# A change to a kernel

A Trainium2 kernel in Tile. Each change is traced through the code before it is run; then its result is given, and at the end why.

## The inputs

From the reference program:

~~~python
D_MODEL = 1024
BATCH = 1
SEQ = 256
DEPTH = 2
GRID_W = 64
CTX_LEN = 256
N_MIXERS = 4
Q_BLOCK = 128
ROPE_THETA = 10000.0
NORM_EPS = 1e-6
CONV_WIDTH = 31
CONV_PAD = CONV_WIDTH // 2
GQA_HEADS = 16
GQA_KV_HEADS = 4
GQA_GROUP = GQA_HEADS // GQA_KV_HEADS
GQA_HEAD_DIM = D_MODEL // GQA_HEADS
POOL_WINDOWS = (2, 4, 8, 16)
POOL_GROUP = D_MODEL // len(POOL_WINDOWS)
MLA_HEADS = 16
MLA_NOPE = 64
MLA_ROPE = 32
MLA_V = 64
MLA_QK = MLA_NOPE + MLA_ROPE
MLA_Q_LORA = 768
MLA_KV_LORA = 256
D_FF = 4 * D_MODEL
N_CONV = (DEPTH + 3) // N_MIXERS
N_GQA = (DEPTH + 2) // N_MIXERS
N_POOL = (DEPTH + 1) // N_MIXERS
N_MLA = DEPTH // N_MIXERS
MEM_LEN = 256
EPS = 1e-6
N_NORMS = 8
D_FF_2 = 2816
RW_HEADS = 8
RW_HEAD_DIM = 64
RW_WIDTH = RW_HEADS * RW_HEAD_DIM
RW_DECAY_RANK = 64
RW_AAA_RANK = 64
RW_GATE_RANK = 128
RW_LN_EPS = 64e-5
RW_SIZES = (RW_WIDTH, RW_WIDTH, RW_WIDTH, RW_DECAY_RANK, RW_AAA_RANK, RW_GATE_RANK)
RT_HEADS = 4
RT_KEY_DIM = 128
RT_VAL_DIM = 128
def setup_inputs(seed=0):
    out = dict(first_inputs(seed))
    for name, value in second_inputs(seed + 1).items():
        if name != "x":
            out[name + "_2"] = value
    return out
def setup_inputs(seed=0):
    import zlib
    import numpy as np
    out = dict(_drawn_inputs(seed))
    spreads = {}
    factors = {'conv_b_dw': 3.282,
     'conv_ln_b': 5.32,
     'gqa_q_norm': 8.0,
     'gqa_k_norm': 8.0,
     'rw_ln_g_2': 4.845,
     'rw_ln_b_2': 4.373,
     'rt_gn_g_2': 3.887,
     'rt_gn_b_2': 3.958,
     'dsa_q_norm_g_2': 6.167,
     'dsa_kv_norm_g_2': 8.0,
     'sc_conv_b_2': 48.675}
    for name, (base, spread) in spreads.items():
        noise = np.random.default_rng([zlib.crc32(name.encode()), seed]).standard_normal(out[name].shape)
        drawn = base * np.exp(spread * noise) if base else spread * noise
        out[name] = __import__('jax').numpy.asarray(drawn.astype(out[name].dtype))
    for name, factor in factors.items():
        out[name] = (out[name] * factor).astype(out[name].dtype)
    return out
~~~

## The kernel

This version passes the check below. Parts that the changes do not touch are left out, as marked.

~~~python
from contextlib import ExitStack
import numpy as np
import concourse.bass as bass
import concourse.tile as tile
from concourse import mybir
from concourse._compat import with_exitstack
F32 = mybir.dt.float32
F32R = mybir.dt.float32r
I32 = mybir.dt.int32
AF = mybir.ActivationFunctionType
ALU = mybir.AluOpType
AX = mybir.AxisListType
PSUM = bass.MemoryType.PSUM
P = 128
D = 1024
KT = 8
T = 256
N_RAW, N_HL, AHEAD = 5, 4, 3
RAW = ("w_mod", "kvd", "rw_w", "dsa")
STORE_A = (24, 46)
STORE_B = (50, 34)
STORE_C = (56, 36)
PE_TAPS = 5
COLS = {}
def _col(name, n):
    COLS[name] = (sum(v[1] for v in COLS.values()), n)
# ... lines 27 to 33 left out
NCOL = sum(v[1] for v in COLS.values())
EV_ORDER = (4, 5, 6, 7, 0, 1, 2, 3, 8, 9, 10, 11)
RT_ORDER = (14, 15, 18, 19, 16, 17, 20, 21, 22, 23, 24, 25)
OD_ORDER = (4, 8, 12, 5, 9, 13, 6, 10, 14, 7, 11, 15)
class Stack:
    def __init__(s, ctx, tc, I, out):
        s.tc, s.nc, s.I, s.out, s.ctx = tc, tc.nc, I, out, ctx
        e = ctx.enter_context
        s.cst = e(tc.tile_pool(name="cst", bufs=1))
        s.sm = e(tc.tile_pool(name="sm", bufs=6))
        s.raw = e(tc.tile_pool(name="raw", bufs=N_RAW))
        s.wh = e(tc.tile_pool(name="wh", bufs=N_HL))
        s.wl = e(tc.tile_pool(name="wl", bufs=N_HL))
        s.acc = e(tc.tile_pool(name="acc", bufs=4, space=PSUM))
        s.mp = e(tc.tile_pool(name="mp", bufs=4, space=PSUM))
        nc = s.nc
        s.cols = s.cst.tile([P, NCOL], F32, name="cols")
        nc.sync.dma_start(s.cols, I["cols"])
        s.cA = s.cst.tile([P, 256], F32, name="cA")
# ... lines 53 to 55 left out
        s.ones = s.cst.tile([P, P], F32, name="ones")
        nc.vector.memset(s.ones, 1.0)
        s.todo, s.ready, s.used, s.asked = s.plan(), {}, 0, 0
    def col(s, name, i=0, n=1):
        o = COLS[name][0]
        return s.cols[:, o + i:o + i + n]
    def u(s, name, dt=F32):
        return s.up.tile([P, T], dt, name=name, tag="u")
    def w(s, name, dt=F32):
        return s.wp.tile([P, 512], dt, name=name, tag="w")
    def t(s, name, n=T):
        return s.u(name)[:, :n] if n <= T else s.w(name)[:, :n]
    def pair(s, name, wide=False):
        if not wide:
            return s.u(name, F32R), s.u(name, F32R)
        a = s.w(name, F32R).rearrange("p (j t) -> p j t", j=2)
        return a[:, 0], a[:, 1]
    def store(s, sizes):
        c = ExitStack()
        s.up = c.enter_context(s.tc.tile_pool(name="up", bufs=sizes[0]))
        s.wp = c.enter_context(s.tc.tile_pool(name="wp", bufs=sizes[1]))
        return c
    def tt(s, o, a, b, op):
        s.nc.vector.tensor_tensor(o, a, b, op)
    def stt(s, o, a, sc, b, op0, op1):
        s.nc.vector.scalar_tensor_tensor(o, a, sc, b, op0, op1)
    def ts(s, o, a, s1, s2, op0, op1=None):
        if op1 is None:
            s.nc.vector.tensor_scalar(o, a, s1, None, op0)
        else:
            s.nc.vector.tensor_scalar(o, a, s1, s2, op0, op1)
    def act(s, o, a, f, **k):
        s.nc.scalar.activation(o, a, f, **k)
    def split(s, h, l, x):
        s.nc.scalar.copy(h, x)
        s.tt(l, x, h.bitcast(F32), ALU.subtract)
    def later_load(s, dst, src):
        with s.tc.issue_after(s.last.ins):
            s.nc.sync.dma_start(dst, src)
    def tr(s, out, a):
        s.nc.tensor.transpose(out, a, s.ident[:a.shape[0], :a.shape[0]])
# ... lines 97 to 128 left out
    def request(s, key):
        nc = s.nc
        name, i, k0 = key
        raw = s.raw.tile([P, 1024], F32, name="raw")
# ... lines 133 to 138 left out
        h = s.wh.tile([P, 1024], F32R, name="wh")
        l = s.wl.tile([P, 1024], F32R, name="wl")
        s.split(h[:, :n], l[:, :n], raw[:, :n])
        return h[:, :n], l[:, :n]
    def weight(s, *key):
        i = s.used
        assert s.todo[i] == key, (s.todo[i], key)
        s.used += 1
        while s.asked < min(len(s.todo), i + 1 + AHEAD):
            s.ready[s.asked] = s.request(s.todo[s.asked])
            s.asked += 1
        return s.ready.pop(i)
    def keep(s, *key):
        raw = s.weight(*key)
        o = []
        for c in range(0, raw.shape[1], 512):
            h, l = s.w("kp", F32R), s.w("kp", F32R)
            s.split(h, l, raw[:, c:c + 512])
            o.append((h, l))
        return o
    def mm3(s, ps, ah, al, bh, bl, start, stop):
        nc = s.nc
        nc.tensor.matmul(ps, ah, bh, start=start, stop=False)
        nc.tensor.matmul(ps, ah, bl, start=False, stop=False)
        nc.tensor.matmul(ps, al, bh, start=False, stop=stop)
    def acc_ps(s, n=512):
        return s.acc.tile([P, 512], F32, name="accp", tag="accp")[:, :n]
    def mps(s, n=512):
        return s.mp.tile([P, 512], F32, name="mpp", tag="mpp")[:, :n]
    def linear(s, jobs, X, n, evac, kmaj=0, cols=P):
        K = len(X)
# ... lines 170 to 182 left out
    def linear_tok(s, jobs, X, toks, evac):
        for name, i in jobs:
            hl = [s.weight(name, i, k0) for k0 in (0, 1)]
            for t in range(toks):
                ps = s.acc_ps(T)
                tok = slice(t * P, t * P + P)
                for k in range(8):
                    w = slice(k % 4 * T, k % 4 * T + T)
                    h, l = hl[k // 4]
                    s.mm3(ps, X[k][0][:, tok], X[k][1][:, tok], h[:, w], l[:, w], k == 0, k == 7)
                evac(i, t, ps)
    def rsqrt(s, v, shape, iters=3):
        y = s.sm.tile(shape, F32, name="nry")
        s.ts(y.bitcast(I32), v.bitcast(I32), -0.5, float(0x5F3759DF), ALU.mult, ALU.add)
        for _ in range(iters):
            a = s.sm.tile(shape, F32, name="nra")
            s.tt(a, y, y, ALU.mult)
            b = s.sm.tile(shape, F32, name="nrb")
            s.stt(b, a, -0.5, v, ALU.mult, ALU.mult)
            y2 = s.sm.tile(shape, F32, name="nry")
            s.stt(y2, b, 1.5, y, ALU.add, ALU.mult)
            y = y2
        return y
    def tok_rstd(s, parts, n, div, eps):
# ... lines 207 to 213 left out
        ss = s.sm.tile([P, nt], F32, name="ss")
        s.nc.vector.tensor_reduce(ss, ps.rearrange("p (t f) -> p t f", t=nt), AX.X, ALU.add)
        v = s.sm.tile([P, nt], F32, name="nv")
        s.ts(v, ss, 1.0 / div, eps, ALU.mult, ALU.add)
        return s.rsqrt(v, [P, nt])
    def bcast(s, y, n, mul=None):
        nt = n // P
        rx = s.t("rx", n)
        rv = rx.rearrange("p (t f) -> p t f", t=nt)
        yb = y.unsqueeze(2).to_broadcast([P, nt, P])
        if mul is None:
            s.nc.vector.tensor_copy(rv, yb)
# ... lines 226 to 231 left out
    def head_bcast(s, y, nt):
        rx = s.t("rx", nt * P)
        s.nc.vector.tensor_copy(rx.rearrange("p (t h f) -> p t h f", t=nt, h=2),
                                y.unsqueeze(3).to_broadcast([P, nt, 2, 64]))
        ps = s.mps(nt * P)
        for i in range(nt):
            s.tr(ps[:, i * P:(i + 1) * P], rx[:, i * P:(i + 1) * P])
        return ps
    def head_sums(s, f, n, st):
        sq = s.t("sq", n)
        s.act(sq, f, AF.Square)
        ps = s.mps(n)
        for i in range(n // P):
            s.tr(ps[:, i * P:(i + 1) * P], sq[:, i * P:(i + 1) * P])
        s.nc.vector.tensor_reduce(st, ps.rearrange("p (t h f) -> p t h f", h=2, f=64), AX.X, ALU.add)
    class SqSum:
        def __init__(q, s, n, total=KT, apart=True):
            q.s, q.n, q.i, q.total, q.apart, q.acc, q.last = s, n, 0, total, apart, None, None
# ... lines 250 to 264 left out
        def parts(q):
            return [q.acc] + ([q.last] if q.last is not None else [])
    def rms(s, x, n=T, eps=1e-6):
        q = s.SqSum(s, n, apart=n <= T)
        for k in range(KT):
            q.add(*x(k))
        return s.tok_rstd(q.parts(), n, float(D), eps)
    def prep(s, x, gname, g0, wide=False):
        X = []
        for k in range(KT):
            g = s.col(gname, g0 + k)
            h, l = s.pair("xp", wide)
            s.nc.scalar.mul(h, x(k), g)
            s.stt(l, x(k), g, h.bitcast(F32), ALU.mult, ALU.subtract)
            X.append((h, l))
        return X
    def mod_setup(s):
        s.csil = s.cst.tile([P, 8, 32], F32, name="csil")
        s.nc.vector.memset(s.csil, 0.0)
        s.act(s.csil[:, :, 0:2], s.col("c", 0, 16).rearrange("p (v k) -> p k v", v=2), AF.Silu)
        s.mod = [s.cst.tile([P, 48, 2], F32, name=f"mod{i}") for i in range(2)]
    def mod_chunk(s, layer, c):
# ... lines 287 to 298 left out
        su = s.sm.tile([P, 2, 2], F32, name="msum")
        nc.vector.tensor_reduce(su, pt.rearrange("p (h j v) -> p h v j", h=2, j=4)[:, :, 0:2, :], AX.X, ALU.add)
        b = s.col("b_mod", layer * 48 + 2 * c, 2).unsqueeze(2).to_broadcast([P, 2, 2])
        s.tt(s.mod[layer][:, 2 * c:2 * c + 2, :], su, b, ALU.add)
    def mod_gain(s, layer, part, gname):
        g = s.cst.tile([P, 8, 2], F32, name=f"G{layer}_{part}")
        b = s.col(gname, layer * 8, 8).unsqueeze(2).to_broadcast([P, 8, 2])
        s.stt(g, s.mod[layer][:, part * 8:part * 8 + 8, :], 1.0, b, ALU.add, ALU.mult)
        return g
    def norm_mod(s, layer, gain, shift_part, nv, joint=True):
# ... lines 309 to 311 left out
        X = [[] for _ in range(nv)]
        for k in range(KT):
            a = s.t("nm", n)
            for v in range(nv):
# ... lines 316 to 319 left out
                if not joint:
                    X[v].append(s.split_new(a[:, sl], T))
            if joint:
                X[0].append(s.split_new(a, n))
        return X[0] if joint else X
    def split_new(s, x, n, wide=False):
        if n == T:
            h, l = s.pair("sp", wide)
        else:
            h, l = s.w("sp", F32R), s.w("sp", F32R)
        s.split(h, l, x)
        return h, l
    def res_mod(s, layer, part, nv):
        def evac(m, ps):
            for v in range(nv):
                x = s.xs[v][m]
                s.stt(x, ps[:, v * T:v * T + T], s.mod[layer][:, part * 8 + m, v:v + 1], x,
                      ALU.mult, ALU.add)
        return evac
    def mlp(s, layer, X, nv, after=None):
        n = nv * T
        for q in range(4):
            H = [None] * 8
            def ev(m, ps):
                r = s.t("nm", n)
                s.act(r, ps, AF.Relu)
                s.tt(r, r, r, ALU.mult)
                H[m % 8] = s.split_new(r, n, True)
                if after is not None:
                    after(m)
# ... lines 350 to 359 left out
    def mem_setup(s):
        mt = [s.w("mem") for _ in range(4)]
        for j in range(4):
            s.nc.sync.dma_start(mt[j].rearrange("p (k t) -> p k t", k=2), s.I["mem"][:, 2 * j:2 * j + 2])
        mk = lambda k: mt[k // 2][:, k % 2 * T:k % 2 * T + T]
        s.memX = s.prep(mk, "mem_g", 0, True)
        s.mem_y = s.cst.tile([P, 2], F32, name="mem_y")
        s.nc.vector.tensor_copy(s.mem_y, s.rms(lambda k: [mk(k)]))
        s.mem_r = s.u("mem_r")
        s.nc.vector.tensor_copy(s.mem_r, s.bcast(s.mem_y, T))
    def mem_kv(s, l):
        def evk(m, ps):
            kv = s.u("mkv")
            s.tt(kv, ps, s.mem_r, ALU.mult)
            s.nc.sync.dma_start(s.kvd[l, 0][:, m * T:m * T + T], kv)
        s.linear([(f"xa_wk{l}", m) for m in range(4)], s.memX, T, evk)
        def evv(c, t, ps):
            kv = s.u("mkv")
            s.ts(kv, ps, s.mem_y[:, t:t + 1], None, ALU.mult)
            o = t * 512 + c * 256
            s.nc.sync.dma_start(s.kvd[l, 1][:, o:o + 256], kv)
        s.linear_tok([(f"xa_wv{l}", c) for c in range(2)], s.memX, 2, evv)
    def conv_layer(s, fill):
        nc = s.nc
        with s.tc.tile_pool(name="cu", bufs=2) as cu:
            g1 = s.mod_gain(0, 1, "norm1_g")
            X = s.norm_mod(0, g1, 0, 2)
            cv = []
            mean = None
            for j in range(8):
                ps = {}
                if True:
                    def keep_ps(i, p):
                        ps[i // 8] = p
# ... lines 394 to 396 left out
                    u = cu.tile([P, 2, 286], F32, name="u")
# ... lines 398 to 414 left out
                    s.tt(of, of, cp, ALU.add)
                    cv.append(of)
                    if mean is None:
                        mean = s.mps(512)
# ... lines 419 to 426 left out
            Z = []
            for j in range(8):
# ... lines 429 to 431 left out
                s.act(b, a, AF.Silu, scale=s.col("ln_g", j), bias=s.col("ln_b", j))
                Z.append(s.split_new(b, 512))
            s.linear([("pw2", m) for m in range(8)], Z, 512, s.res_mod(0, 2, 2), kmaj=3)
    def softmax(s, sp, n, scale, scale_ap=None):
        nc = s.nc
        mx = s.sm.tile([P, 1], F32, name="mx")
        nc.vector.tensor_reduce(mx, sp, AX.X, ALU.max)
        nb = s.sm.tile([P, 1], F32, name="nb")
# ... lines 440 to 444 left out
        sm = s.sm.tile([P, 1], F32, name="sme")
        s.act(e, sp, AF.Exp, scale=scale if scale_ap is None else scale_ap, bias=nb, accum_out=sm)
        ri = s.sm.tile([P, 1], F32, name="ri")
# ... lines 448 to 450 left out
    def probs_T(s, pr, n, ph, pl, tok):
        nk = n // P
        pt = s.mps(n)
        for j in range(nk):
            s.tr(pt[:, j * P:(j + 1) * P], pr[:, j * P:(j + 1) * P])
        pv = pt.rearrange("p (k q) -> p k q", k=nk)
        for j in range(0, nk, 2):
            w = min(2, nk - j)
            s.split(ph[j // 2][:, :w, tok], pl[j // 2][:, :w, tok], pv[:, j:j + w])
    def probs_tiles(s, n):
        return [[s.w("pt", F32R).rearrange("p (k t) -> p k t", k=2) for _ in range(n)] for _ in range(2)]
    def staged(s, units):
        live = []
        units = iter(units)
        more = True
        while more or live:
            u = next(units, None) if more else None
            more = u is not None
            if more:
                live.append(u)
            for g in reversed(list(live)):
                try:
                    next(g)
                except StopIteration:
                    live.remove(g)
    def rotate(s, f, o, rope):
        sh = s.u("rsh")
        s.nc.vector.stream_shuffle(sh, f, [(i + 16) % 32 for i in range(32)])
        a = s.u("ra")
        s.tt(a, f, rope[:, 0:T], ALU.mult)
        b = s.u("rb")
        s.tt(b, sh, rope[:, T:2 * T], ALU.mult)
        s.tt(o, a, b, ALU.add)
    def gqa_layer(s):
# ... lines 485 to 488 left out
        X, XC = s.norm_mod(1, gain, 0, 2, joint=False)
        with s.tc.tile_pool(name="gqa", bufs=1) as gp:
            kst = gp.tile([P, 2, 4, 2], F32, name="kst")
            kf = []
            for m in range(2):
                h, l = s.weight("w_qkv", 8 + m, 0)
                ps = s.acc_ps(512)
                for v, x in enumerate((X, XC)):
                    for k in range(8):
                        w = slice(k * P, k * P + P)
                        s.mm3(ps[:, v * T:v * T + T], h[:, w], l[:, w], x[k][0], x[k][1], k == 0, k == 7)
                kf.append(s.w("kf"))
                nc.scalar.copy(kf[m], ps)
                s.head_sums(kf[m], 512, kst[:, m])
            kv_ = s.sm.tile([P, 16], F32, name="kv_")
            s.ts(kv_, kst.rearrange("p a b c -> p (a b c)"), 1.0 / 64, 1e-6, ALU.mult, ALU.add)
            ky = s.rsqrt(kv_, [P, 16]).rearrange("p (m t h) -> p m t h", t=4, m=2)
            V = [[s.w("gv", F32R).rearrange("p (t f) -> p t f", t=2) for _ in range(2)] for _ in range(2)]
# ... lines 507 to 516 left out
            K = []
            for m in range(2):
# ... lines 519 to 521 left out
                s.rotate(kn[:, :T], kn[:, :T], rope)
                K.append(s.split_new(kn, 512))
            qring = []
            for i in range(2):
                q = [s.w("qz", F32R).rearrange("p (a t) -> p a t", a=2) for _ in range(2)]
                for z in q:
                    nc.gpsimd.memset(z.bitcast(F32), 0.0)
                qring.append(q)
            qst = gp.tile([P, 8, 2, 2], F32, name="qst")
            qsc = gp.tile([P, 8, 2, 2], F32, name="qsc")
            O = [None] * 8
            qz = {}
            def evq(m, ps):
                s.head_sums(ps, T, qst[:, m])
                v = s.sm.tile([P, 4], F32, name="qv")
# ... lines 537 to 550 left out
            def head(m, a):
# ... lines 552 to 554 left out
                for qt in range(2):
                    tok = slice(qt * P, qt * P + P)
                    sp = s.acc_ps(512)
                    s.mm3(sp, qh[:, a, tok], ql[:, a, tok], K[kt][0], K[kt][1], True, True)
                    sps.append(sp)
                yield
                ph, pl = s.probs_tiles(2)
                for qt in range(2):
                    tok = slice(qt * P, qt * P + P)
                    pr = s.softmax(sps[qt], 512, None, qsc[:, m, qt, a:a + 1])
                    s.probs_T(pr, 512, ph, pl, tok)
                yield
                po = s.acc_ps(T)
                pp = slice(a * 64, a * 64 + 64)
# ... lines 569 to 573 left out
            def work():
                for m in range(8):
                    if m % 2 == 0:
                        s.linear([("w_qkv", m), ("w_qkv", m + 1)], X, T, evq)
                    for a in range(2):
                        yield head(m, a)
            s.staged(work())
            s.linear([("w_o", m) for m in range(8)], O, T, s.res_mod(1, 2, 1), kmaj=3)
    def post(s, gname, g0, scale):
        ho = [None] * KT
        q = s.SqSum(s, T)
        def evac(m, ps):
            q.add(ps)
            ho[m] = s.u("ho")
            s.nc.scalar.mul(ho[m], ps, s.col(gname, g0 + m))
        def finish():
            y = s.tok_rstd(q.parts(), T, float(D), 1e-6)
            bc = s.bcast(y, T, None if scale == 1.0 else scale)
            for k in range(KT):
                s.tt(ho[k], ho[k], bc, ALU.mult)
                s.tt(s.x[k], s.x[k], ho[k], ALU.add)
        return evac, finish
    def pre(s, l, i, wide=False):
        X = s.prep(lambda k: s.x[k], "norm_g", (l * 8 + i) * 8, wide)
        y = s.rms(lambda k: [s.x[k]])
        yk = s.sm.tile([P, 2], F32, name="yk")
        s.nc.vector.tensor_copy(yk, y)
        r = s.u("rbc")
        s.nc.scalar.copy(r, s.bcast(y, T))
        return X, yk, r
    def ffn(s, l, j):
        X, _, r = s.pre(l, 6 * j, True)
        sg = {}
        H = [None] * 22
        def evg(m, ps):
            a = s.u("ga")
            s.tt(a, ps, r, ALU.mult)
            sg[m] = s.u("gb")
            s.act(sg[m], a, AF.Silu)
        def evu(m, ps):
            a = s.u("gu")
            s.tt(a, ps, r, ALU.mult)
            s.tt(a, a, sg.pop(m), ALU.mult)
            H[m] = s.split_new(a, T, m < 12)
        for c in range(11):
            for n, e in ((f"ffn_g{l}{j}", evg), (f"ffn_u{l}{j}", evu)):
                s.linear([(n, 2 * c), (n, 2 * c + 1)], X, T, e, kmaj=2 if c == 0 else 0)
        ev, fin = s.post("norm_g", (l * 8 + 6 * j + 1) * 8, 0.5)
        s.linear([(f"ffn_d{l}{j}", m) for m in range(8)], H, T, ev)
        fin()
    def xattn(s, l):
        X, y, _ = s.pre(l, 4)
        sc = s.sm.tile([P, 2], F32, name="xsc")
        s.ts(sc, y, float(np.float32(128.0 ** -0.5)), None, ALU.mult)
        Q, O = [None] * 4, [None] * 4
        def evq(m, ps):
            Q[m] = s.split_new(ps, T)
        s.linear([(f"xa_wq{l}", m) for m in range(4)], X, T, evq, kmaj=3)
        KV = s.keep("kvd", l, 0) + s.keep("kvd", l, 1)
        def head(m):
            sps = []
            for qt in range(2):
                tok = slice(qt * P, qt * P + P)
                sp = s.mps(T)
                kh, kl = KV[m // 2]
                ks = slice(m % 2 * T, m % 2 * T + T)
                s.mm3(sp, Q[m][0][:, tok], Q[m][1][:, tok], kh[:, ks], kl[:, ks], True, True)
                sps.append(sp)
            yield
            ph, pl = s.probs_tiles(1)
            for qt in range(2):
                tok = slice(qt * P, qt * P + P)
                pr = s.softmax(sps[qt], T, None, sc[:, qt:qt + 1])
                s.probs_T(pr, T, ph, pl, tok)
            yield
            po = s.acc_ps(T)
            for t in range(2):
                vh, vl = KV[2 + t]
                e = slice(m * P, m * P + P)
                s.mm3(po, vh[:, e], vl[:, e], ph[0][:, t], pl[0][:, t], t == 0, t == 1)
            O[m] = s.split_new(po, T)
        s.staged(head(m) for m in range(4))
        ev, fin = s.post("norm_g", (l * 8 + 5) * 8, 1.0)
        s.linear([(f"xa_wo{l}", m) for m in range(8)], O, T, ev)
        fin()
    def group_norm(s, o, nh, hd, eps):
        nc = s.nc
        sh = [P, nh]
        mu = s.sm.tile(sh, F32, name="gmu")
        nc.vector.tensor_reduce(mu, o, AX.X, ALU.add)
        mm = s.sm.tile(sh, F32, name="gmm")
        s.ts(mm, mu, 1.0 / hd, None, ALU.mult)
        s.tt(o, o, mm.unsqueeze(2).to_broadcast([P, nh, hd]), ALU.subtract)
        sq = s.t("gsq", nh * hd).rearrange("p (h f) -> p h f", h=nh)
        s.act(sq, o, AF.Square)
        va = s.sm.tile(sh, F32, name="gva")
        nc.vector.tensor_reduce(va, sq, AX.X, ALU.add)
        v2 = s.sm.tile(sh, F32, name="gv2")
        s.ts(v2, va, 1.0 / hd, eps, ALU.mult, ALU.add)
        y = s.rsqrt(v2, sh)
        s.tt(o, o, y.unsqueeze(2).to_broadcast([P, nh, hd]), ALU.mult)
    def even_mixer(s):
        X, yk, r = s.pre(0, 2)
        Y = [None] * 8
        with s.tc.tile_pool(name="rw", bufs=1) as rp:
            rw = s.rwkv_in(rp, X, r)
        with s.tc.tile_pool(name="rwo", bufs=4) as op:
            s.rwkv_out(op, rw, Y)
            s.retention(X, r, yk, Y)
        ev, fin = s.post("norm_g", 3 * 8, 1.0)
        s.linear([("ev_out", m) for m in range(8)], Y, T, ev)
        fin()
    def retention(s, X, r, yk, Y):
        nc = s.nc
        cR = [s.w("cR") for _ in range(3)]
        for j in range(3):
            s.later_load(cR[j].rearrange("p (a t) -> p a t", a=2), s.I["cR"][:, 2 * j:2 * j + 2])
        v = [s.w("rtv") for _ in range(2)]
        def evv(c, t, ps):
            s.ts(v[t][:, c * 256:c * 256 + 256], ps, yk[:, t:t + 1], None, ALU.mult)
        s.linear_tok([("ev_v", c) for c in range(2)], X, 2, evv)
        o = [s.w("rto") for _ in range(2)]
        for hp in range(2):
            qk = [None] * 4
            def evqk(m, ps):
                i = 2 * ((m - 14) // 4) + m % 2
                f = s.w("qk")
                s.tt(f[:, 0:T], ps, r, ALU.mult)
                nc.sync.dma_start(f[0:64, T:2 * T], f[64:128, 0:T])
                nc.sync.dma_start(f[64:128, T:2 * T], f[0:64, 0:T])
                s.tt(f, f, cR[0], ALU.mult)
                qk[i] = s.u("qkr")
                s.tt(qk[i], f[:, 0:T], f[:, T:2 * T], ALU.add)
            s.linear([("ev_in", m) for m in RT_ORDER[4 * hp:4 * hp + 4]], X, T, evqk)
            for i in range(2):
                h = 2 * hp + i
                q, k = qk[i], qk[2 + i]
                dm = cR[1 + h // 2][:, h % 2 * T:h % 2 * T + T]
                s0 = s.mps(384)
                nc.tensor.matmul(s0[:, 0:T], k[:, 0:P], q, start=True, stop=True)
                nc.tensor.matmul(s0[:, T:384], k[:, P:T], q[:, P:T], start=True, stop=True)
                w0 = s.w("rw0")
                s.tt(w0[:, 0:T], s0[:, 0:T], dm, ALU.mult)
                s.tt(w0[:, T:384], s0[:, T:384], dm[:, 0:P], ALU.mult)
                he = slice(h * P, h * P + P)
                ob = s.mps(T)
                nc.tensor.matmul(ob[:, 0:P], w0[:, 0:P], v[0][:, he], start=True, stop=True)
                nc.tensor.matmul(ob[:, P:T], w0[:, P:T], v[0][:, he], start=True, stop=False)
                nc.tensor.matmul(ob[:, P:T], w0[:, T:384], v[1][:, he], start=False, stop=True)
                for t in range(2):
                    nc.scalar.copy(o[t][:, he], ob[:, t * P:t * P + P])
        for t in range(2):
            s.group_norm(o[t].rearrange("p (h f) -> p h f", h=4), 4, P, 1e-6)
        def evg(m, ps):
            h = m - 22
            a = s.u("ga")
            s.tt(a, ps, r, ALU.mult)
            g = s.u("gb")
            s.act(g, a, AF.Silu)
            pt = s.mps(T)
            for t in range(2):
                s.tr(pt[:, t * P:t * P + P], o[t][:, h * P:h * P + P])
            b = s.u("gu")
            s.act(b, pt, AF.Identity, scale=s.col("gn_g", h), bias=s.col("gn_b", h))
            s.tt(b, b, g, ALU.mult)
            Y[4 + h] = s.split_new(b, T)
        s.linear([("ev_in", m) for m in RT_ORDER[8:]], X, T, evg)
    def rwkv_in(s, rp, X, r):
        nc = s.nc
        rm = s.w("rmask")
        s.later_load(rm, s.I["cW"][:, 0:512])
        rmask = rm[:, 0:T]
        tri = rm[:, T:2 * T]
        lev = [s.w("lev") for _ in range(2)]
        s.later_load(lev[0], s.I["cW"][:, 512:1024])
        s.later_load(lev[1][:, 0:384], s.I["cW"][:, 1024:1408])
        sh = [None] * 14
        pring = [rp.tile([P, T + 1], F32, name=f"rwp{i}") for i in range(3)]
        for p in pring:
            nc.gpsimd.memset(p[:, 0:1], 0.0)
        aring = [[s.w("ar") for a in range(2)] for i in range(2)]
        for i in range(2):
            for a in range(2):
                nc.gpsimd.memset(aring[i][a][64 - a * 64:128 - a * 64], 0.0)
        def ev(m, ps):
            p = pring[m % 3]
            s.tt(p[:, 1:T + 1], ps, r, ALU.mult)
            d = s.u("ga")
            s.tt(d, p[:, 0:T], p[:, 1:T + 1], ALU.subtract)
            sh[m] = s.u("rsh")
            s.stt(sh[m], d, s.col("mu", m), p[:, 1:T + 1], ALU.mult, ALU.add)
        s.linear([("ev_in", 12), ("ev_in", 13)], X, T, ev, kmaj=2)
        lw = s.keep("rw_w", 0, 0) + s.keep("rw_w", 0, 1)
        lo = s.w("lo")
        s.act(lo[0:64, 0:T], sh[12][0:64], AF.Tanh)
        nc.scalar.copy(lo[64:128, 0:T], sh[12][64:128])
        s.act(lo[:, T:2 * T], sh[13], AF.Sigmoid)
        LH, LL = s.split_new(lo, 512)
        ld, am, gt = [], [], []
        for m in range(4):
            for j in range(3):
                ps = s.mps(T)
                w = slice(m * P, m * P + P)
                i = slice(T, 2 * T) if j == 2 else slice(0, T)
                s.mm3(ps, lw[j][0][:, w], lw[j][1][:, w], LH[:, i], LL[:, i], True, True)
                a = s.u("lor")
                if j == 0:
                    s.act(a, ps, AF.Sigmoid, bias=s.col("w0", m))
                    s.ts(a, a, -float(np.exp(-0.5)), None, ALU.mult)
                    ld.append(a)
                elif j == 1:
                    s.act(a, ps, AF.Sigmoid, bias=s.col("a0", m))
                    am.append(a)
                else:
                    nc.scalar.copy(a, ps)
                    gt.append(a)
        s.linear([("ev_in", m) for m in EV_ORDER], X, T, ev)
        kk = []
        st = s.sm.tile([P, 4, 2, 2], F32, name="kst")
        for m in range(4):
            a = s.u("kk")
            s.ts(a, sh[4 + m], s.col("k_k", m), None, ALU.mult)
            s.head_sums(a, T, st[:, m])
            kk.append(a)
        v = s.sm.tile([P, 16], F32, name="kv_")
        s.ts(v, st.rearrange("p m t h -> p (m t h)"), 1e-24, None, ALU.max)
        y = s.rsqrt(v, [P, 16]).rearrange("p (m t h) -> p m t h", m=4, t=2)
        for m in range(4):
            s.tt(kk[m], kk[m], s.head_bcast(y[:, m], 2), ALU.mult)
        rw = dict(gt=gt, lev=lev, bon=[], fu=[], bf=[], dex=[], mg={}, rhs=[], y0=[])
        tv = "p (t q) -> p t q"
        for m in range(4):
            kt = s.u("ktl")
            s.ts(am[m], am[m], -1.0, None, ALU.add)
            a1 = s.u("ga")
            s.ts(a1, am[m], s.col("k_a", m), 1.0, ALU.mult, ALU.add)
            s.tt(kt, a1, sh[4 + m], ALU.mult)
            bq = s.u("gb")
            s.stt(bq, sh[m], s.col("r_k", m), kt, ALU.mult, ALU.mult)
            bps = s.mps(T)
            nc.tensor.matmul(bps, s.bones, bq, start=True, stop=True)
            bon = s.u("bon")
            s.tt(bon, bps, sh[8 + m], ALU.mult)
            rw["bon"].append(bon)
            cum = s.u("cum")
            nc.vector.tensor_tensor_scan(cum, rmask, ld[m], 0.0, ALU.mult, ALU.add)
            dsum = s.sm.tile([P, 1], F32, name="dsum")
            s.tt(dsum, cum[:, 127:128], cum[:, 191:192], ALU.add)
            cc = s.u("cc")
            cv = cum.rearrange("p (t z q) -> p t z q", t=2, z=2)
            nc.vector.tensor_copy(cc, cum)
            s.tt(cc.rearrange("p (t z q) -> p t z q", t=2, z=2)[:, :, 0], cv[:, :, 0],
                 cv[:, :, 0, 63:64].to_broadcast([P, 2, 64]), ALU.subtract)
            cm = s.u("cm")
            s.tt(cm, cc, ld[m], ALU.subtract)
            ep = s.u("ep")
            s.act(ep, cc, AF.Exp)
            en = s.u("en")
            s.act(en, cc, AF.Exp, scale=-1.0)
            s.act(cm, cm, AF.Exp)
            dex = s.sm.tile([P, 1], F32, name="dex")
            s.act(dex, dsum, AF.Exp)
            rw["dex"].append(dex)
            fu = s.w("arf").rearrange("p (t j q) -> p t j q", t=2, j=2)
            s.tt(fu[:, :, 0], kk[m].rearrange(tv, t=2), cm.rearrange(tv, t=2), ALU.mult)
            s.tt(fu[:, :, 1], sh[m].rearrange(tv, t=2), ep.rearrange(tv, t=2), ALU.mult)
            ar = aring[m % 2]
            for a in range(2):
                pp = slice(a * 64, a * 64 + 64)
                nc.scalar.copy(ar[a][pp], fu[pp].rearrange("p t j q -> p (t j q)"))
            f1 = s.u("fu1")
            nc.gpsimd.tensor_copy(f1, fu[:, 1].rearrange("p j q -> p (j q)"))
            rw["fu"].append(f1)
            bt = s.u("bt")
            s.stt(bt, am[m], 1.0, kk[m], ALU.add, ALU.mult)
            s.tt(bt, bt, en, ALU.mult)
            ktt = s.u("ktt")
            s.tt(ktt, kt, en, ALU.mult)
            tp = s.mps(512)
            for j, src in enumerate((sh[8 + m][:, 0:P], sh[8 + m][:, P:T], bt[:, 0:P], ktt[:, 0:P])):
                s.tr(tp[:, j * P:j * P + P], src)
            tm = s.w("tm")
            nc.scalar.copy(tm, tp)
            pf = s.mps(P)
            nc.tensor.matmul(pf, tm[:, 384:512], tm[:, 0:P], start=True, stop=True)
            bf = s.u("bf")
            nc.scalar.copy(bf[:, P:T], pf)
            nc.vector.tensor_copy(bf[:, 0:P], tm[:, 256:384])
            rw["bf"].append(bf)
            rhs, y0 = s.u("rhs"), s.u("y0")
            for t in range(2):
                tok = slice(t * P, t * P + P)
                mg = s.w("mg").rearrange("p (a q) -> p a q", a=2)
                ng = s.w("ng").rearrange("p (a q) -> p a q", a=2)
                p1 = s.mps(512).rearrange("p (a q) -> p a q", a=2)
                p2 = s.mps(512).rearrange("p (a q) -> p a q", a=2)
                trb = tri.unsqueeze(1).to_broadcast([P, 2, T])
                for a in range(2):
                    nc.tensor.matmul(p1[:, a], bt[:, tok], ar[a][:, t * T:t * T + T], start=True, stop=True)
                for a in range(2):
                    nc.tensor.matmul(p2[:, a], ktt[:, tok], ar[a][:, t * T:t * T + T], start=True, stop=True)
                s.tt(mg, p1, trb, ALU.mult)
                s.tt(ng, p2, trb, ALU.mult)
                rw["mg"][m, t] = mg
                pn = s.mps(T)
                for a in range(2):
                    hd = slice(a * 64, a * 64 + 64)
                    nc.tensor.matmul(pn[hd], tm[:, t * P + a * 64:t * P + a * 64 + 64], ng[:, a],
                                     start=True, stop=True)
                nv = s.u("nv")
                nc.scalar.copy(nv[:, 0:P], pn[:, 0:P])
                nc.scalar.copy(y0[:, tok], pn[:, P:T])
                pt = s.mps(P)
                s.tr(pt, nv[:, 0:P])
                nc.scalar.copy(rhs[:, tok], pt)
            rw["rhs"].append(rhs)
            rw["y0"].append(y0)
        return rw
    def rwkv_out(s, op, rw, Y):
        nc = s.nc
        lv = lambda i: rw["lev"][i // 4][:, i % 4 * P:i % 4 * P + P]
        groups = [(t, mp) for t in range(2) for mp in range(2)]
        q4 = "p (g q) -> p g q"
        def masked(g, i):
            t, mp = g
            ml = op.tile([P, 4, P], F32, name="ml")
            for j in range(2):
                s.tt(ml[:, 2 * j:2 * j + 2], rw["mg"][2 * mp + j, t][:, :, 0:P],
                     lv(i).unsqueeze(1).to_broadcast([P, 2, P]), ALU.mult)
            return ml
        def flip(xt):
            px = s.mps(512).rearrange(q4, g=4)
            for j in range(4):
                s.tr(px[:, j], xt[:, j])
            x = s.w("xx").rearrange(q4, g=4)
            nc.scalar.copy(x, px)
            return x
        XT, XX = {}, {}
        for g in groups:
            xt = s.w("xt").rearrange(q4, g=4)
            s.tt(xt, masked(g, 0), s.ident.unsqueeze(1).to_broadcast([P, 4, P]), ALU.add)
            XT[g], XX[g] = xt, flip(xt)
        def step(g, i):
            ml = masked(g, i)
            pa = s.mps(512).rearrange(q4, g=4)
            for j in range(4):
                nc.tensor.matmul(pa[:, j], ml[:, j], XX[g][:, j], start=True, stop=True)
            ya = s.w("xy").rearrange(q4, g=4)
            nc.scalar.copy(ya, pa)
            yield
            pb = s.mps(512).rearrange(q4, g=4)
            for j in range(4):
                nc.tensor.matmul(pb[:, j], ya[:, j], XT[g][:, j], start=True, stop=True)
            xt = s.w("xt").rearrange(q4, g=4)
            s.tt(xt, XT[g], pb, ALU.add)
            XT[g] = xt
            if i < 6:
                yield
                XX[g] = flip(xt)
        s.staged(step(g, i) for i in range(1, 7) for g in groups)
        S = [None] * 4
        YO = [None] * 4
        for t in range(2):
            tok = slice(t * P, t * P + P)
            for m in range(4):
                xt = XT[t, m // 2]
                rhs = rw["rhs"][m]
                if t == 1:
                    pas = s.mps(P)
                    nc.tensor.matmul(pas, rw["fu"][m][:, 0:P], S[m], start=True, stop=True)
                    s.stt(rhs[:, tok], pas, -1.0, rhs[:, tok], ALU.mult, ALU.add)
                pu = s.mps(T).rearrange("p (a f) -> p a f", a=2)
                U = s.u("U")[:, :P]
                for a in range(2):
                    nc.tensor.matmul(pu[:, a], xt[:, 2 * (m % 2) + a], rhs[:, tok], start=True, stop=True)
                for a in range(2):
                    hd = slice(a * 64, a * 64 + 64)
                    nc.scalar.copy(U[:, hd], pu[:, a, hd])
                py = s.mps(P)
                if t == 1:
                    nc.tensor.matmul(py, S[m], rw["fu"][m][:, P:T], start=True, stop=True)
                    nc.vector.tensor_tensor(rw["y0"][m][:, tok], rw["y0"][m][:, tok], py, ALU.add)
                    py = s.mps(P)
                for a in range(2):
                    hd = slice(a * 64, a * 64 + 64)
                    nc.tensor.matmul(py[hd], U[:, hd], rw["mg"][m, t][:, a, P:T], start=True, stop=True)
                if t == 0:
                    YO[m] = s.u("yo")
                s.tt(YO[m][:, tok], rw["y0"][m][:, tok], py, ALU.add)
                if t == 0:
                    pS = s.mps(P)
                    nc.tensor.matmul(pS, rw["bf"][m][:, 0:P], U, start=True, stop=True)
                    S[m] = s.u("S")[:, :P]
                    s.tt(S[m], pS, rw["bf"][m][:, P:T], ALU.add)
                    s.stt(S[m], S[m], rw["dex"][m], s.bones, ALU.mult, ALU.mult)
        for m in range(4):
            pt = s.mps(T)
            for t in range(2):
                s.tr(pt[:, t * P:t * P + P], YO[m][:, t * P:t * P + P])
            yo = s.u("yot")
            nc.scalar.copy(yo, pt)
            s.group_norm(yo.rearrange("p (g f) -> p g f", f=64), 4, 64, 64e-5)
            pt = s.mps(T)
            for t in range(2):
                s.tr(pt[:, t * P:t * P + P], yo[:, t * P:t * P + P])
            b = s.u("gb")
            s.act(b, pt, AF.Identity, scale=s.col("rln_g", m), bias=s.col("rln_b", m))
            s.tt(b, b, rw["bon"][m], ALU.add)
            s.tt(b, b, rw["gt"][m], ALU.mult)
            Y[m] = s.split_new(b, T)
    def odd_mixer(s):
        nc = s.nc
        X, yk, r = s.pre(1, 2)
        Y = [None] * 8
        with s.tc.tile_pool(name="od", bufs=1) as op:
            cq = [s.u("cq") for _ in range(3)]
            ki = s.u("ki")
            def ev(m, ps):
                if m == 3:
                    s.tt(ki[:72], ps[:72], r[:72], ALU.mult)
                else:
                    s.tt(cq[m], ps, r, ALU.mult)
            s.linear([("od_in", m) for m in range(4)], X, T, ev, kmaj=3)
            wqi = s.keep("dsa", 1, 0)
            wuq = s.keep("dsa", 0, 0)
            q = s.SqSum(s, T, total=2)
            for m in range(2):
                q.add(cq[m])
            y = s.tok_rstd(q.parts(), T, 256.0, 1e-6)
            bq = s.bcast(y, T)
            CQ = []
            for m in range(2):
                s.stt(cq[m], cq[m], s.col("dq", m), bq, ALU.mult, ALU.mult)
                CQ.append(s.split_new(cq[m], T))
            q = s.SqSum(s, T, total=1)
            q.add(cq[2])
            y = s.tok_rstd(q.parts(), T, 128.0, 1e-6)
            bk = s.bcast(y, T)
            s.stt(cq[2], cq[2], s.col("dkv"), bk, ALU.mult, ALU.mult)
            CK = s.split_new(cq[2], T)
            pt = s.mps(T)
            for t in range(2):
                s.tr(pt[:, t * P:t * P + P], cq[2][:, t * P:t * P + P])
            CT = s.split_new(pt, T)
            kih, kil = [op.tile([P, 2, T], F32R, name=f"ki{i}") for i in range(2)]
            nc.gpsimd.memset(kih.bitcast(F32), 0.0)
            nc.gpsimd.memset(kil.bitcast(F32), 0.0)
            kd = s.u("kd")
            nc.sync.dma_start(kd[64:128], ki[0:64])
            s.split(kih[0:64, 0], kil[0:64, 0], ki[0:64])
            s.split(kih[64:128, 1], kil[64:128, 1], kd[64:128])
            wi = op.tile([P, 2, 8], F32, name="wi")
            pw = s.mps(T)
            for t in range(2):
                s.tr(pw[:, t * P:t * P + 72], ki[:72, t * P:t * P + P])
            s.ts(wi, pw.rearrange("p (t f) -> p t f", t=2)[:, :, 64:72], float(512.0 ** -0.5), None, ALU.mult)
            scr = s.w("scr").rearrange("p (t k) -> p t k", t=2)
            for m in range(4):
                ps = s.acc_ps(T)
                for k in range(2):
                    w = slice(m * P, m * P + P)
                    s.mm3(ps, wqi[k][0][:, w], wqi[k][1][:, w], CQ[k][0], CQ[k][1], k == 0, k == 1)
                ih, il = s.split_new(ps, T)
                for a in range(2):
                    hd = 2 * m + a
                    for t in range(2):
                        tok = slice(t * P, t * P + P)
                        lp = s.mps(T)
                        s.mm3(lp, ih[:, tok], il[:, tok], kih[:, a], kil[:, a], True, True)
                        rl = s.u("rl")
                        s.act(rl, lp, AF.Relu)
                        if hd == 0:
                            s.ts(scr[:, t], rl, wi[:, t, hd:hd + 1], None, ALU.mult)
                        else:
                            s.stt(scr[:, t], rl, wi[:, t, hd:hd + 1], scr[:, t], ALU.mult, ALU.add)
            bias = s.w("dbias").rearrange("p (t k) -> p t k", t=2)
            NEG, TAKEN = -1.0e38, -3.0e38
            for t in range(2):
                n = (t + 1) * P
                wk = s.u("wk")
                nc.gpsimd.affine_select(wk[:, :n], scr[:, t, :n], pattern=[[-1, n]], compare_op=ALU.is_ge,
                                        fill=NEG, base=t * P, channel_multiplier=1)
                for rnd in range(8):
                    m8 = s.sm.tile([P, 8], F32, name="m8")
                    nc.vector.max(out=m8, in_=wk[:, :n])
                    w2 = s.u("wk")
                    nc.vector.match_replace(out=w2[:, :n], in_to_replace=m8, in_values=wk[:, :n],
                                            imm_value=TAKEN)
                    wk = w2
                s.ts(bias[:, t, :n], wk[:, :n], -2.0e38, -1.0e30, ALU.is_gt, ALU.mult)
                nc.gpsimd.affine_select(bias[:, t, :n], bias[:, t, :n], pattern=[[-1, n]],
                                        compare_op=ALU.is_ge, fill=-1.0e30, base=t * P, channel_multiplier=1)
            held = {}
            usr = [op.tile([P, T + 2], F32, name=f"us{i}") for i in range(2)]
# ... lines 1068 to 1086 left out
            LQ = []
            wuk = s.keep("dsa", 2, 0)
            wuv = s.keep("dsa", 3, 0)
            for m in range(4):
# ... lines 1091 to 1095 left out
                for a in range(2):
# ... lines 1097 to 1099 left out
                    s.mm3(pq, kh[:, w], kl[:, w], qh, ql, True, True)
                    LQ.append(s.split_new(pq, T, True))
            s.linear([("od_in", m) for m in OD_ORDER], X, T, evs)
            OL = [None] * 8
            def head(hd):
                lh, ll = LQ[hd]
                sms = []
                for t in range(2):
# ... lines 1108 to 1110 left out
                    s.mm3(sp[:, :n], lh[:, tok], ll[:, tok], CK[0][:, :n], CK[1][:, :n], True, True)
                    sms.append(sp)
                yield
                ph, pl = s.probs_tiles(1)
                for t in range(2):
# ... lines 1116 to 1120 left out
                    s.probs_T(pr, n, ph, pl, tok)
                yield
                po = s.acc_ps(T)
                s.mm3(po, CT[0][:, 0:P], CT[1][:, 0:P], ph[0][:, 0], pl[0][:, 0], True, False)
                s.mm3(po[:, P:], CT[0][:, P:T], CT[1][:, P:T], ph[0][:, 1, P:], pl[0][:, 1, P:], False, True)
                OL[hd] = s.split_new(po, T)
                if hd % 2 == 0:
                    return
                yield
                m = hd // 2
                py = s.acc_ps(T)
# ... lines 1132 to 1135 left out
                Y[m] = s.split_new(py, T)
            s.staged(head(hd) for hd in range(8))
        ev2, fin = s.post("norm_g", (8 + 3) * 8, 1.0)
        s.linear([("od_out", m) for m in range(8)], Y, T, ev2)
        fin()
    def finish(s, x):
        for k in range(KT):
            s.nc.sync.dma_start(s.out[:, k], x[k])
    def program(s, upto=None):
        nc = s.nc
        dp = s.ctx.enter_context(s.tc.tile_pool(name="kvd", bufs=1, space=bass.MemoryType.DRAM))
        s.kvd = dp.tile([2, 2, P, 1024], F32, name="kvd")
        xp = s.cst.tile([P, KT, T], F32, name="x")
        s.x = [xp[:, k] for k in range(KT)]
        s.mod_setup()
        with s.tc.tile_pool(name="xc", bufs=1) as cp:
            xc = cp.tile([P, KT, T], F32, name="xc")
            s.xs = [s.x, [xc[:, k] for k in range(KT)]]
            with s.store(STORE_A):
# ... lines 1155 to 1165 left out
                def fill(j):
                    for c in range(8 + 2 * j, 10 + 2 * j):
                        s.mod_chunk(0, c)
# ... lines 1169 to 1172 left out
                X = s.norm_mod(0, g, 3, 2)
                def after(m):
                    if m % 4 == 3:
                        for c in range(3 * (m // 4), 3 * (m // 4) + 3):
                            s.mod_chunk(1, c)
# ... lines 1178 to 1180 left out
            with s.store(STORE_B):
# ... lines 1182 to 1185 left out
                X = s.norm_mod(1, g, 3, 1)
# ... lines 1187 to 1198 left out
def stack_kernel(ctx, tc, I, out, upto=None):
    Stack(ctx, tc, I, out).program(upto)
def _consts():
# ... lines 1202 to 1206 left out
    C, S = np.zeros((64, T), f), np.zeros((64, T), f)
# ... lines 1208 to 1212 left out
    o["cG"] = np.stack([np.tile(C, (2, 1)), np.tile(S, (2, 1))], 1).astype(f)
    inv = (f(10000.0) ** (-np.arange(64, dtype=f) / f(64))).astype(f)
    ang = (pos.astype(f)[None, :] * inv[:, None]).astype(f)
    C = np.tile(np.cos(ang), (2, 1))
    S = np.concatenate([-np.sin(ang), np.sin(ang)], 0)
    lg = np.log1p(-np.exp2(-5.0 - np.arange(4)))
    rel = np.arange(T)[None, :] - np.arange(P)[:, None]
    M = [np.where(rel >= 0, np.exp(np.maximum(rel, 0) * g), 0.0) * 128.0 ** -0.5 for g in lg]
    o["cR"] = np.stack([C, S] + M, 1).astype(f)
    s_, t_ = np.arange(P)[:, None], np.arange(P)[None, :]
    rm = np.broadcast_to((np.arange(T) % 64 != 0).astype(f), (P, T))
    tri = np.concatenate([-(s_ < t_).astype(f), (s_ <= t_).astype(f)], 1)
    lev = [((s_ // (2 * b) == t_ // (2 * b)) & (s_ // b % 2 == 0) & (t_ // b % 2 == 1)).astype(f)
           for b in (1, 2, 4, 8, 16, 32, 64)]
    o["cW"] = np.concatenate([rm, tri] + lev, 1).astype(f)
    return o
def _pack(w):
    K, M = w.shape
    return w.reshape(K // P, P, M // P, P).transpose(2, 1, 0, 3).reshape(M // P, P, K)
def _pack_tok(w):
    M = w.shape[1]
    return w.reshape(2, 4, P, M // T, T).transpose(3, 0, 2, 1, 4).reshape(M // T, 2, P, 1024)
def _fm(x):
    return np.ascontiguousarray(x.T.reshape(-1, P, x.shape[0]).transpose(1, 0, 2))
def layout(i):
# ... lines 1238 to 1240 left out
    parts = {
# ... lines 1242 to 1245 left out
        "gq": np.tile(i["gqa_q_norm"][0], 2)[:, None], "gk": np.tile(i["gqa_k_norm"][0], 2)[:, None],
# ... lines 1247 to 1274 left out
    z = np.zeros((64, 512), np.float32)
    rw = [np.concatenate([i["rw_w2_2"][0], z], 0), np.concatenate([z, i["rw_a2_2"][0]], 0), i["rw_g2_2"][0]]
    o["rw_w"] = np.stack([np.concatenate(rw[:2], 1), np.concatenate([rw[2], np.zeros_like(rw[2])], 1)])[None]
    od = i["od_w_in_2"][0]
    od = np.concatenate([od[:, :456], np.zeros((D, 56), np.float32), od[:, 456:]], 1)
# ... lines 1280 to 1290 left out
def build(nc, arrays, upto=None):
    I = {n: nc.dram_tensor(n, a.shape, F32, kind="ExternalInput").ap() for n, a in arrays.items()}
    out = nc.dram_tensor("out_0_dram", (P, KT, T), F32, kind="ExternalOutput").ap()
    with tile.TileContext(nc) as tc:
        stack_kernel(tc, I, out, upto)
def kernel(**inputs):
    import concourse.bacc as bacc
    from concourse.bass_utils import run_bass_kernel_spmd
    arrays = layout(inputs)
    nc = bacc.Bacc("TRN2", target_bir_lowering=False, num_devices=1)
    build(nc, arrays)
    r = run_bass_kernel_spmd(nc, [arrays], core_ids=[0])
    o = np.asarray(r.results[0]["out_0_dram"])
    return np.ascontiguousarray(o.transpose(2, 1, 0).reshape(1, T, D))
~~~

## The check

Each version is built for the chip and then run in the instruction-level simulator with its race detector on. The run must end, and the outputs must be finite and agree with the reference within bounds. A version can fail by a data race, a semaphore race, a deadlock, NaN or inf, wrong values, a read of memory that it has not written, or a refusal by the build. The simulator fills memory that was never written with NaN and refuses most reads of bytes that still belong to an earlier tile. Tile gives a tile its slot at its first write; tiles of one tag take their slots in the order in which the code first writes them, while other ready work may be reordered; a deadlock over slots is found when the kernel is built. The race detector takes semaphore waits and drains, with what follows from them, as order. Queue order serves between TensorE's matmuls and transposes, except in the row-tile case below; on another engine it does not order a compute instruction's write after an earlier compute instruction's read, whatever the distance. It also counts as data races, when nothing orders them, two engines on one PSUM bank and 32-partition quadrant, reads included; two matmuls from different row tiles of one tiling mode into one bank and quadrant; and two Pool instructions in which different Q7 cores both read or both write the same 16 partitions, the cores being counted from each operand's start partition. A wait on an engine's compute instruction covers its earlier compute instructions. Most reads of SBUF or PSUM bytes last written under another tensor's name are refused, padding included.

## Change 1, to the kernel above

~~~diff
--- before.py
+++ after.py
@@ -751,8 +751,8 @@
         pring = [rp.tile([P, T + 1], F32, name=f"rwp{i}") for i in range(3)]
         for p in pring:
             nc.gpsimd.memset(p[:, 0:1], 0.0)
-        aring = [[s.w("ar") for a in range(2)] for i in range(2)]
-        for i in range(2):
+        aring = [[s.w("ar") for a in range(2)] for i in range(4)]
+        for i in range(4):
             for a in range(2):
                 nc.gpsimd.memset(aring[i][a][64 - a * 64:128 - a * 64], 0.0)
         def ev(m, ps):
@@ -800,9 +800,10 @@
         y = s.rsqrt(v, [P, 16]).rearrange("p (m t h) -> p m t h", m=4, t=2)
         for m in range(4):
             s.tt(kk[m], kk[m], s.head_bcast(y[:, m], 2), ALU.mult)
-        rw = dict(gt=gt, lev=lev, bon=[], fu=[], bf=[], dex=[], mg={}, rhs=[], y0=[])
+        rw = dict(gt=gt, lev=lev, bon=[], fu=[], bf=[None] * 4, dex=[], mg={},
+                  rhs=[None] * 4, y0=[None] * 4)
         tv = "p (t q) -> p t q"
-        for m in range(4):
+        def unit(m):
             kt = s.u("ktl")
             s.ts(am[m], am[m], -1.0, None, ALU.add)
             a1 = s.u("ga")
@@ -837,7 +838,7 @@
             fu = s.w("arf").rearrange("p (t j q) -> p t j q", t=2, j=2)
             s.tt(fu[:, :, 0], kk[m].rearrange(tv, t=2), cm.rearrange(tv, t=2), ALU.mult)
             s.tt(fu[:, :, 1], sh[m].rearrange(tv, t=2), ep.rearrange(tv, t=2), ALU.mult)
-            ar = aring[m % 2]
+            ar = aring[m]
             for a in range(2):
                 pp = slice(a * 64, a * 64 + 64)
                 nc.scalar.copy(ar[a][pp], fu[pp].rearrange("p t j q -> p (t j q)"))
@@ -849,6 +850,7 @@
             s.tt(bt, bt, en, ALU.mult)
             ktt = s.u("ktt")
             s.tt(ktt, kt, en, ALU.mult)
+            yield
             tp = s.mps(512)
             for j, src in enumerate((sh[8 + m][:, 0:P], sh[8 + m][:, P:T], bt[:, 0:P], ktt[:, 0:P])):
                 s.tr(tp[:, j * P:j * P + P], src)
@@ -859,15 +861,16 @@
             bf = s.u("bf")
             nc.scalar.copy(bf[:, P:T], pf)
             nc.vector.tensor_copy(bf[:, 0:P], tm[:, 256:384])
-            rw["bf"].append(bf)
+            rw["bf"][m] = bf
             rhs, y0 = s.u("rhs"), s.u("y0")
+            trb = tri.unsqueeze(1).to_broadcast([P, 2, T])
             for t in range(2):
+                yield
                 tok = slice(t * P, t * P + P)
                 mg = s.w("mg").rearrange("p (a q) -> p a q", a=2)
                 ng = s.w("ng").rearrange("p (a q) -> p a q", a=2)
                 p1 = s.mps(512).rearrange("p (a q) -> p a q", a=2)
                 p2 = s.mps(512).rearrange("p (a q) -> p a q", a=2)
-                trb = tri.unsqueeze(1).to_broadcast([P, 2, T])
                 for a in range(2):
                     nc.tensor.matmul(p1[:, a], bt[:, tok], ar[a][:, t * T:t * T + T], start=True, stop=True)
                 for a in range(2):
@@ -875,6 +878,7 @@
                 s.tt(mg, p1, trb, ALU.mult)
                 s.tt(ng, p2, trb, ALU.mult)
                 rw["mg"][m, t] = mg
+                yield
                 pn = s.mps(T)
                 for a in range(2):
                     hd = slice(a * 64, a * 64 + 64)
@@ -886,8 +890,9 @@
                 pt = s.mps(P)
                 s.tr(pt, nv[:, 0:P])
                 nc.scalar.copy(rhs[:, tok], pt)
-            rw["rhs"].append(rhs)
-            rw["y0"].append(y0)
+            rw["rhs"][m] = rhs
+            rw["y0"][m] = y0
+        s.staged(unit(m) for m in range(4))
         return rw
     def rwkv_out(s, op, rw, Y):
         nc = s.nc
~~~

### Trace

1. The hunks in order.
- `aring` grows from 2×2 to 4×2 tiles of tag "w" ([128, 512] fp32), with four more GpSimd memsets.
- `rw["bf"]`, `rw["rhs"]` and `rw["y0"]` become indexed lists; the loop body becomes the generator `unit(m)`.
- `ar = aring[m]`.
- A `yield` comes before `tp = s.mps(512)`.
- `trb` is hoisted, and a `yield` opens each t trip.
- A `yield` comes between `mg`/`ng` and `pn`.
- `s.staged(unit(m) ...)` interleaves the units. This touches tags "u", "w", "mpp" (4 banks) and the `sm` tags `dsum`, `dex`.

2. Emission order. The segments of a unit are:
- S0: up to `ktt`.
- S1: `tp`, `tm`, `pf`, `bf`.
- S2: `p1`, `p2`, `mg`, `ng` for t=0.
- S3: `pn`, `nv`, `pt` for t=0.
- S4 and S5: the same two for t=1.

`staged` adds one unit per round and runs the newest first.
- R1: 0.S0
- R2: 1.S0, 0.S1
- R3: 2.S0, 1.S1, 0.S2
- R4: 3.S0, 2.S1, 1.S2, 0.S3
- R5: 3.S1, 2.S2, 1.S3, 0.S4
- R6: 3.S2, 2.S3, 1.S4, 0.S5
- R7: 3.S3, 2.S4, 1.S5
- R8: 3.S4, 2.S5
- R9: 3.S5

Are the appended lists still in order? `bon`, `dex` and `fu` are appended in S0, in rounds 1 to 4, so m = 0, 1, 2, 3. `tok`, `ng`, `ar` and `tm` are locals of each generator, and `rw["rhs"][m]` is set before StopIteration. The indices hold.

3. Who writes `aring`? For a=0 the memset covers `[64:128]` and `nc.scalar.copy(ar[0][0:64], ...)` covers the rest, all 512 columns; a=1 is the mirror. Each tile is complete under its own name before `p1`/`p2` read it in S2 and S4. Do the added memsets race on Q7 cores? Not among themselves: neighbouring memsets write disjoint partitions, `[64:128]` and `[0:64]`, and those with the same start put the same cores on the same partitions; starts 0 and 64 are legal. Each ring tile now has a single writer unit, so the old rewrite of `aring[m % 2]` disappears.

4. PSUM tag "mpp", 4 slots. `bps` is read by `bon` in S0, `tp` and `pf` in S1, `p1` and `p2` by the two `s.tt` in S2, and `pn` and `pt` in S3. No PSUM tile crosses a `yield`, so at most two are held in code order. `pn[hd]` writes quadrants 0–1 and then 2–3, each with `start=True`, unchanged. Each tile has one reading engine. PSUM cannot close a cycle alone.

5. `sm` tags have 6 slots. Four `dex` tiles live into `rwkv_out`, and `dsum` dies within S0. Four is under six.

6. Pool sizes. The `store` around `even_mixer` is in the left-out part of `program`. The constants are B = (50, 34) and C = (56, 36), so "w" has 34 or 36 slots and "u" has 50 or 56. Pool sizes are unchanged, so SBUF space does not grow. The question is slot demand in first-write order.

7. Tag "w" through the units. Live at R1: `rm` 1, `lev` 2, `aring` 8, total 11. `lw` and `LH`/`LL` have died, and X is narrow (`s.pre(0, 2)`), so it sits in "u". Earlier, during the low-rank matmuls: 11 + `lw` 6 (three pairs are read; the fourth is never read) + `lo`, LH, LL 3, plus 2, gives at most 22. Later, `tm` is live S1–S5 (4 at most), `mg` persists (8 at the end), `ng` spans one yield (3 at most) and `fu` dies in S0. At R6: 11 + 4 + 6 + 3 = 24. That fits in 34.

8. Tag "u": the baseline at entry to unit 0.
- X: 8 pairs, 16 tiles, still read by `retention`.
- `r`: 1.
- `sh[0..11]`: 12. `sh[12]` and `sh[13]` died at `lo`.
- `ld`, `am`, `gt`: 12.
- `kk`: 4.

The total is 45. `mem_r` was a "u" tile of whichever store ran `mem_setup`, which is left out; it can only add.

9. The peak in the passing code, as a check on the constant. In S0, `kt` gives 46. `a1` gives 47 and is freed together with `sh[4+m]` when `kt` is written. `kt` is first written after `a1`, so the level is then 45. `bq` is transient, and `bon` gives 46. `cum` and `cc` give 48, and `cum` dies at the broadcast subtract, 47. `cm` gives 48 and `ld[m]` dies, 47. `ep` and `en` give 49, and `cc` dies, 48. The `fu` writes free `cm`, `ep` and `sh[m]`, 45. `f1` gives 46. `bt` gives 47 and frees `am` and `kk`, 45. `ktt` gives 46 and frees `kt` and `en`, 44.

So S0 nets −1 and peaks at +4. S1 frees `sh[8+m]` and adds `bf`, net 0. S3 at t=0 adds `nv`, `y0` and `rhs` and frees `nv`, net +2 with a peak of +3. S4 frees `bt` and `ktt`, net −2. S5 is +1 transient. A whole unit nets −1, so the sequential peak is 49, in unit 0. That fits 50 or 56, in agreement with the passing constant.

10. The same count in the new order.
- R1: 45, peak 49, ends at 44.
- R2: 1.S0 peaks at 48, ends at 43; 0.S1 leaves 43.
- R3: 2.S0 peaks at 47, ends at 42; 1.S1 and 0.S2 leave 42.
- R4: 3.S0 peaks at 46, ends at 41; 0.S3 peaks at 44, ends at 43.
- R5: 1.S3 peaks at 46, ends at 45; 0.S4 gives 43.
- R6: 2.S3 peaks at 46, ends at 45; 1.S4 gives 43; 0.S5 is transient at 44.
- R7: 3.S3 peaks at 46; 2.S4 gives 43.
- R8: 41.

The maximum is 49, in 0.S0, the same point and value as before. The closing level of 41 matches the sequential 45 − 4. Whatever unseen tiles add to the baseline, they add equally to both versions.

11. Can the early memsets block the weight stream? All eight `aring` tiles are first written before `s.keep("rw_w", ...)` in tag order. The tiles of tag "w" at entry are X and the first 12 pairs of H from the previous `ffn`. All of them are released by matmuls earlier in code order, which need no later "w" tile. With demand at most 24 of 34, every first write finds a slot freed by earlier code. No `s.weight` call lies inside `unit`, so the `todo` assertion sees the same sequence.

12. State across instructions. `tensor_tensor_scan` is a single instruction with initial value 0.0, and `unit` has no `accum_out`. The only accumulation groups are single matmuls with `start=True, stop=True`. `am[m]` is changed in place only by its own unit. `trb` is a view of `rm`, which `later_load` writes before any read. All matmuls keep K=128, so interleaving brings no second row tile into a bank. All semaphores come from Tile; none is hand-placed or removed.

13. Weighing. The arithmetic per head is unchanged and only reordered, with every dependency carried by tiles. The riskiest new demand is slot pressure: four more long-lived "w" tiles and interleaved "u" lifetimes. The counts give 24 of at least 34 and an unchanged peak of 49. The riskiest new access is the `p1`/`p2` read of `ar[a]` two rounds after its write, while later units run S0; `ar = aring[m]` closes it. A slot deadlock through the unseen store setup is the remaining possibility, and no printed line produces it. The forecast is a pass.

Verdict before the run: it passes the check (chance of passing: 88 in 100).

### Result

The version passed the check.

## Why change 1 passed

A near version produced NaN or inf:

~~~text
NonfiniteError: mpp_14203 has 82 nonfinite elements, 0.1251220703125%
~~~

From that version to this one:

~~~diff
--- before.py
+++ after.py
@@ -752,6 +752,6 @@
         for p in pring:
             nc.gpsimd.memset(p[:, 0:1], 0.0)
-        aring = [[s.w("ar") for a in range(2)] for i in range(2)]
-        for i in range(2):
+        aring = [[s.w("ar") for a in range(2)] for i in range(4)]
+        for i in range(4):
             for a in range(2):
                 nc.gpsimd.memset(aring[i][a][64 - a * 64:128 - a * 64], 0.0)
@@ -839,5 +839,5 @@
             s.tt(fu[:, :, 0], kk[m].rearrange(tv, t=2), cm.rearrange(tv, t=2), ALU.mult)
             s.tt(fu[:, :, 1], sh[m].rearrange(tv, t=2), ep.rearrange(tv, t=2), ALU.mult)
-            ar = aring[m % 2]
+            ar = aring[m]
             for a in range(2):
                 pp = slice(a * 64, a * 64 + 64)
~~~

The fragile place is the read of `ar[a]` by the `p1`/`p2` matmuls. A unit fills `ar` before its first `yield` and reads it two and four rounds later. `staged` runs the newest generator first, so unit 2's `nc.scalar.copy(ar[a][pp], ...)` is traced in R3 ahead of unit 0's first `p1`, and unit 3's in R4 ahead of unit 1's.

The deciding rule comes from the code: a read takes what was last written in traced order. `ar = aring[m]` with `range(4)` gives each unit its own two tiles.

With `aring[m % 2]`, units 0 and 1 multiply their own `bt` and `ktt` by the `fu` of units 2 and 3, at both t. The accesses are ordered, so this is bad data and no race. The factor `en` (exp of `-cc`) then meets `cm` and `ep` of another unit and does not cancel against them.

The message names `mpp_14203`; 82 at 0.125% is 82 of 65536, a [128, 512] extent, which is also the allocated size of every "mpp" tile. It is likely `pa`, `pb` or `px` in `rwkv_out`, where the oversized `mg` is multiplied repeatedly; the message does not name the instruction.

In the original kernel `aring[m % 2]` was safe because the plain loop traced both reads before the next overwrite. Behaviour on a chip: not run.

The trace in hindsight. The order in step 2 and step 13's "`ar = aring[m]` closes it" decided it.

Step 7, "11 + 4 + 6 + 3 = 24": `aring[0]` is last read in R5, so R6 peaks at 9 + 4 + 5 + 3 = 21; steps 11 and 13 repeat 24.

Step 9, "a peak of +3": `rhs` is first written after the transpose that last reads `nv`, so +2. The S3 peaks of step 10 become 43, 45, 45, 45; the maximum of 49 stands. Step 9 also has "`kt` gives 46. `a1` gives 47" in the wrong order: `a1` is first written before `kt`, so `a1` gives 46 and `kt` gives 47; the level of 45 that follows is right.

Resting on left-out lines: step 6 (which store), step 7 (the fourth `lw` pair, `request`), step 11 (tiles at entry). The pass settles the slot-deadlock doubt.

To carry over. When a loop body becomes a generator under `staged`, list each buffer indexed `m % n` and check, in the traced newest-first order, that unit m's last read comes before unit m+n's write. Where it does not, the reads stay ordered but take the later unit's data.
